# A change to a kernel

A Trainium2 kernel in raw Bass. Each change is traced through the code before it is run; then its result is given, and at the end why.

## The inputs

From the reference program:

~~~python
D_MODEL = 1024
BATCH = 1
SEQ = 1024
DEPTH = 1
HEAD_DIM = 64
N_Q_HEADS = 8
N_KV_HEADS = 2
GROUP = N_Q_HEADS // N_KV_HEADS
ATTN_WIDTH = N_Q_HEADS * HEAD_DIM
KV_WIDTH = N_KV_HEADS * HEAD_DIM
WINDOW = 128
BLOCK = 128
ROPE_THETA = 10000.0
LRU_WIDTH = D_MODEL // 2
LRU_HEADS = 8
LRU_BLOCK = LRU_WIDTH // LRU_HEADS
LRU_C = 8.0
CONV_WIDTH = 4
N_EXPERTS = 32
TOP_K = 4
D_EXPERT = D_MODEL
SWIGLU_LIMIT = 7.0
SWIGLU_ALPHA = 1.702
MOE_CHUNK = 128
NORM_EPS = 1e-6
NEG_INF = -1e30
IN_SPLITS = (ATTN_WIDTH, KV_WIDTH, KV_WIDTH, LRU_WIDTH, LRU_WIDTH, D_MODEL, D_MODEL)
IN_WIDTH = sum(IN_SPLITS)
kernel_name = "hybrid_swa_sink_rglru_moe_block"
_drawn_inputs = setup_inputs
def setup_inputs(seed: int = 0) -> dict:
    key = jax.random.key(seed)
    ks = jax.random.split(key, 24)
    f32 = jnp.float32
    nrm = lambda k, shape, scale: jax.random.normal(k, shape, f32) * scale
    a0 = jax.random.uniform(ks[9], (DEPTH, LRU_WIDTH), f32, 0.9, 0.999)
    s0 = a0 ** (1.0 / LRU_C)
    lru_lambda = jnp.log(s0) - jnp.log1p(-s0)
    return {
        "x": nrm(ks[0], (BATCH, SEQ, D_MODEL), 1.0),
        "positions": jnp.broadcast_to(jnp.arange(SEQ, dtype=jnp.int32), (BATCH, SEQ)),
        "norm_mix_g": 1.0 + nrm(ks[1], (DEPTH, D_MODEL), 0.02),
        "w_in": nrm(ks[2], (DEPTH, D_MODEL, IN_WIDTH), D_MODEL ** -0.5),
        "conv_w": nrm(ks[3], (DEPTH, CONV_WIDTH, LRU_WIDTH), CONV_WIDTH ** -0.5),
        "conv_b": nrm(ks[4], (DEPTH, LRU_WIDTH), 0.01),
        "w_rg": nrm(ks[5], (DEPTH, LRU_HEADS, LRU_BLOCK, LRU_BLOCK), LRU_BLOCK ** -0.5),
        "b_rg": nrm(ks[6], (DEPTH, LRU_WIDTH), 0.01),
        "w_ig": nrm(ks[7], (DEPTH, LRU_HEADS, LRU_BLOCK, LRU_BLOCK), LRU_BLOCK ** -0.5),
        "b_ig": nrm(ks[8], (DEPTH, LRU_WIDTH), 0.01),
        "lru_lambda": lru_lambda,
        "attn_sinks": nrm(ks[10], (DEPTH, N_Q_HEADS), 0.5),
        "w_attn_o": nrm(ks[11], (DEPTH, ATTN_WIDTH, D_MODEL), ATTN_WIDTH ** -0.5),
        "w_lru_o": nrm(ks[12], (DEPTH, LRU_WIDTH, D_MODEL), LRU_WIDTH ** -0.5),
        "w_out": nrm(ks[13], (DEPTH, D_MODEL, D_MODEL), D_MODEL ** -0.5),
        "norm_ffn_g": 1.0 + nrm(ks[14], (DEPTH, D_MODEL), 0.02),
        "w_router": nrm(ks[15], (DEPTH, D_MODEL, N_EXPERTS), D_MODEL ** -0.5),
        "b_router": nrm(ks[16], (DEPTH, N_EXPERTS), 0.01),
        "w_gate_up": nrm(ks[17], (DEPTH, N_EXPERTS, D_MODEL, 2 * D_EXPERT), D_MODEL ** -0.5),
        "b_gate_up": nrm(ks[18], (DEPTH, N_EXPERTS, 2 * D_EXPERT), 0.01),
        "w_down": nrm(ks[19], (DEPTH, N_EXPERTS, D_EXPERT, D_MODEL), D_EXPERT ** -0.5),
        "b_down": nrm(ks[20], (DEPTH, N_EXPERTS, D_MODEL), 0.01),
        "norm_final_g": 1.0 + nrm(ks[21], (D_MODEL,), 0.02),
    }
def setup_inputs(seed=0):
    import zlib
    import numpy as np
    out = dict(_drawn_inputs(seed))
    spreads = {}
    factors = {'b_rg': 22.093,
     'b_ig': 7.015,
     'attn_sinks': 8.0,
     'b_gate_up': 8.0,
     'b_down': 8.0,
     'norm_final_g': 7.556}
    for name, (base, spread) in spreads.items():
        noise = np.random.default_rng([zlib.crc32(name.encode()), seed]).standard_normal(out[name].shape)
        drawn = base * np.exp(spread * noise) if base else spread * noise
        out[name] = __import__('jax').numpy.asarray(drawn.astype(out[name].dtype))
    for name, factor in factors.items():
        out[name] = (out[name] * factor).astype(out[name].dtype)
    return out
~~~

## The kernel

This version passes the check below. Parts that the changes do not touch are left out, as marked.

~~~python
import concourse.bass as bass
from concourse import mybir
from contextlib import ExitStack
import math
SEQ, D = 1024, 1024
P = 128
NT = SEQ // P
KD = D // P
HALF = 512
N_Q, N_KV, HD = 8, 2, 64
GROUP = N_Q // N_KV
QW, KVW, LW = N_Q * HD, N_KV * HD, D // 2
LM = LW // P
CONV = 4
NE, TOPK = 32, 4
MAXS = 2 * NE
NJ = MAXS + 2
NU = 6
SLOTS = 8
TAIL = 32
QUART = P // TAIL
QC = D // QUART
UNIT = KD * HALF
SHIFT = 4
SUBS = 24
NBUF = 4
# ... lines 27 to 38 left out
NEG_INF = -1e30
# ... lines 40 to 46 left out
def hybrid_decoder_block(nc, x, positions, norm_mix_g, w_in, conv_w, conv_b, w_rg, b_rg, w_ig, b_ig,
# ... lines 48 to 52 left out
    ds = bass.ds
# ... lines 54 to 68 left out
    with ctx:
        def sb(name, shape, dt=f32):
            return ctx.enter_context(nc.sbuf_tensor(name, shape, dt))
        def sem(name):
            return ctx.enter_context(nc.semaphore(name))
        f32r = mybir.dt.float32r
        def sub_unit(n):
# ... lines 76 to 81 stand in the diff
        ring = sb("ring", [P, SLOTS * UNIT])
        at_s = next_base()
        region_s = sb("region_s", [P, LM * SEQ])
        at_a = next_base()
        region_a = sb("region_a", [P, A_COLS])
        at_m = next_base()
        region_m = sb("region_m", [P, LM * (SEQ + 3) + LM * SEQ])
        def over(name, shape, base, col):
            return nc.alloc_sbuf_tensor_at(name, shape, f32r, offset=base + 4 * col)
# ... lines 91 to 94 left out
        def half_slot(n, count=1):
            return ring[:, n * UNIT // 2:(n + count) * UNIT // 2]
# ... lines 97 to 113 left out
        wo_sb = [unit_view(half_slot(8, 2), KD), unit_view(half_slot(10, 2), KD)]
        mask_first = sb("mask_first", [P, 2 * P])[:]
        xin = unit_view(region_m[:, 0:NT * D], NT)
        xr = unit_view(region_m[:, 0:LM * (SEQ + 3)], LM)
        xc = unit_view(region_m[:, LM * (SEQ + 3):LM * (SEQ + 3) + LM * SEQ], LM)
        merged = unit_view(region_m[:, 0:KD * SEQ], KD)
        rows_g = region_m[:, 0:D]
        yrow = [region_m[:, D:2 * D], region_m[:, 3 * D:4 * D]]
# ... lines 122 to 131 stand in the diff
        at = [0]
        def take(n):
            at[0] += n
# ... lines 135 to 147 left out
        squares, ang, turn = region_a[:, 0:D], unit_view(region_a[:, D:D + NT * 32], NT), unit_view(region_a[:, D + NT * 32:D + 2 * NT * 32], NT)
        a2 = prob[0].rearrange("p h k -> p (h k)")
        at[0] = 0
        sgate = [[take(HALF) for _ in range(2)] for _ in range(2)]
        def pieces(name, count, width):
            col = at[0]
            take(count * width)
            return [over(f"{name}{n}", [P, width], at_a, col + n * width)[:] for n in range(count)]
# ... lines 156 to 162 stand in the diff
        m_lo = over("m_lo", [P, KD, SEQ], at_m, 0)
        at[0] = 0
        xb = [take(D), take(D)]
        h2 = [take(D), take(D)]
        h2T, gffn = take(D), take(D)
        logit = take(NT * NE).rearrange("p (t e) -> p t e", t=NT)
# ... lines 169 to 210 left out
        freq = sb("freq", [P, HD // 2])
        convw, convb = sb("convw", [P, CONV, LM]), sb("convb", [P, LM])
        brg, big, lam = sb("brg", [P, LM]), sb("big", [P, LM]), sb("lam", [P, LM])
        clam = sb("clam", [P, 6, LM])
        sink = sb("sink", [P, N_Q])
        ssq, rms, rinv = sb("ssq", [P, 3, NT]), sb("rms", [P, 3, NT]), sb("rinv", [P, 3, NT])
        mx, negm, sume, esink, rden = (sb(n, [P, N_Q]) for n in ("mx", "negm", "sume", "esink", "rden"))
        step_table = sb("step_table", [P, NJ], i32)
        ends = sb("ends", [P, 1], i32)
# ... lines 220 to 226 stand in the diff
            return psum[:, n * HALF:(n + count) * HALF]
        rows_tile_in = [sem(f"rows_tile_in{t}") for t in range(NT)]
        gmix_in, consts_in, small_built = sem("gmix_in"), sem("consts_in"), sem("small_built")
        ident_built, eps_built = sem("ident_built"), sem("eps_built")
        ssq_done, rms_done, rinv_done, xn_done, xT_done, hT_hi_done, hT_lo_done = (
            sem(n) for n in ("ssq_done", "rms_done", "rinv_done", "xn_done", "xT_done", "hT_hi_done", "hT_lo_done"))
        in_hi_done, in_lo_done = sem("in_hi_done"), sem("in_lo_done")
        wxr_in, wyr_in, wq_in, wkv_in, wao_in, wlo_in = (
            sem(n) for n in ("wxr_in", "wyr_in", "wq_in", "wkv_in", "wao_in", "wlo_in"))
        gates_in = [sem(f"gates_in{j}") for j in range(2)]
        wo_in = [sem(f"wo_in{j}") for j in range(2)]
        bd_in, sin_in, sin_done, clam_exp, clam_done = (sem(n) for n in ("bd_in", "sin_in", "sin_done", "clam_exp", "clam_done"))
        branch_mm, branch_out = sem("branch_mm"), sem("branch_out")
        conv_done, ix_done, expa_done, om_done, sqrt_done, scan_done, gelu_done, lru_done = (
            sem(n) for n in ("conv_done", "ix_done", "expa_done", "om_done", "sqrt_done", "scan_done", "gelu_done", "lru_done"))
        q_mm, kv_mm, rope_q_done, rope_k_done, v_done, qkT_mm, qkT_done = (
            sem(n) for n in ("q_mm", "kv_mm", "rope_q_done", "rope_k_done", "v_done", "qkT_mm", "qkT_done"))
        score_mm, score_read, negm_done, exp_done, prob_done = (
            sem(n) for n in ("score_mm", "score_read", "negm_done", "exp_done", "prob_done"))
        pT_mm, pT_done, pv_mm, oT_done = (sem(n) for n in ("pT_mm", "pT_done", "pv_mm", "oT_done"))
        gate_mm, sgate_done, merged_done = (sem(n) for n in ("gate_mm", "sgate_done", "merged_done"))
        gate_hi, gate_lo, o_hi_done, o_lo_done, ow_hi_done, o_mm = (
            sem(n) for n in ("gate_hi", "gate_lo", "o_hi_done", "o_lo_done", "ow_hi_done", "o_mm"))
        wo_hi_done, wo_lo_done, m_hi_done, m_lo_done = (sem(n) for n in ("wo_hi_done", "wo_lo_done", "m_hi_done", "m_lo_done"))
        columns_done, columns_mm = sem("columns_done"), sem("columns_mm")
        bias_in, bias_done, filled = sem("bias_in"), sem("bias_done"), sem("filled")
        wo_mm, x2_done, h2_done, h2T_mm, h2T_done, logit_mm, logit_done = (
            sem(n) for n in ("wo_mm", "x2_done", "h2_done", "h2T_mm", "h2T_done", "logit_mm", "logit_done"))
        xb_in, acc_out, h2_out = ([sem(f"{n}{q}") for q in range(2)] for n in ("xb_in", "acc_out", "h2_out"))
        gffn_in = sem("gffn_in")
        gexp_in, gexp_done, mask_done, rank_mm, slot_done, entry_built, scattered, count_mm, table_done = (
# ... lines 258 to 264 stand in the diff
        rows_in, trows_in = sem("rows_in"), sem("trows_in")
        hi_done, lo_done, sub_mm, rows_lo_done, act_lo_done = (
            sem(n) for n in ("hi_done", "lo_done", "sub_mm", "rows_lo_done", "act_lo_done"))
        sel_ready, gsig_done, glu_step, act_done, actT_mm, actT_done, y_done, added = (
            sem(n) for n in ("sel_ready", "gsig_done", "glu_step", "act_done", "actT_mm", "actT_done", "y_done", "added"))
        trowsT_mm, trowsT_done, tgate_mm, tup_mm, tgsig_done, tglu_step, tact_done, tactT_mm, tactT_done, tdown_mm, ty_done, tadded = (
            sem(n) for n in ("trowsT_mm", "trowsT_done", "tgate_mm", "tup_mm", "tgsig_done", "tglu_step", "tact_done",
                             "tactT_mm", "tactT_done", "tdown_mm", "ty_done", "tadded"))
        fin_done, stored = sem("fin_done"), sem("stored")
        dve_step, pool_step, reg_seen = sem("dve_step"), sem("pool_step"), sem("reg_seen")
# ... lines 275 to 281 left out
        def wait_reg(eng, signal, value):
            eng.wait_ge(signal, value)
            eng.sem_inc(reg_seen)
# ... lines 285 to 288 left out
        def _(sp):
# ... lines 290 to 308 left out
            with nc.allow_non_contiguous_dma("small vectors, one element per partition"):
                for dst, src in loads:
                    sp.dma_start(dst, src).then_inc(consts_in, 16)
# ... lines 312 to 331 left out
            sp.dma_start(wo_sb[0], w_out_v[:, :, 0:HALF]).then_inc(wo_in[0], 16)
            sp.wait_ge(gate_mm, KD * KD)
            sp.dma_start(wo_sb[1], w_out_v[:, :, HALF:D]).then_inc(wo_in[1], 16)
            sp.wait_ge(o_mm, 16 * KD)
            def unit(i, e):
# ... lines 337 to 340 left out
                sp.dma_start(wu[i], s_).then_inc(w_arrived[i], 16)
# ... lines 342 to 354 left out
                unit(i, 0)
            sp.wait_ge(table_done, 1)
            with sp.Fori(0, MAXS) as j:
# ... lines 358 to 364 stand in the diff
                            wait_reg(sp, tdown_mm, before + tail + 1)
                        unit(i, e_next)
                sp.nop()
            total = sp.value_load(ends[0:1, 0:1], min_val=1, max_val=MAXS)
# ... lines 369 to 375 stand in the diff
            for t in range(NT):
                sp.wait_ge(fin_done, t + 1)
                sp.dma_start(out_t[t], fin[t]).then_inc(stored, 16)
            sp.wait_ge(stored, 16 * NT)
        @block.tensor
        def _(pe):
            mm = nc.tensor.matmul
# ... lines 383 to 395 left out
            def branch(n):
# ... lines 397 to 400 left out
                if kind in ("r", "i"):
                    if kind == "r" and th == 0:
                        pe.wait_ge(conv_done, m + 1)
                    mm(bank(4 + n % 4), bd[:, "ri".index(kind), m, :], xc[:, m, toks], start=True, stop=True).then_inc(branch_mm, 1)
                    return
                hi, lo = {"x": (wxr_hi, wxr_lo), "y": (wyr_hi, wyr_lo)}[kind]
# ... lines 407 to 457 left out
            def scores(b):
# ... lines 459 to 464 left out
                for h in range(GROUP):
                    for at_, width, slot_ in keys:
                        for g in range(N_KV):
                            rows = slice(64 * g, 64 * g + 64)
# ... lines 469 to 500 left out
            def gate_piece(n):
                j, k = n // KD, n % KD
                first, final = k == 0, k == KD - 1
                hi, lo = g_hi[n % 2], g_lo[j % 2][:, k, :]
# ... lines 505 to 634 left out
            pe.sem_inc(sub_mm, NBUF)
            pe.sem_inc(tgate_mm)
            pe.sem_inc(tup_mm)
            pe.sem_inc(tdown_mm)
# ... lines 639 to 642 left out
            for q in range(4):
                last = tr(bank(0)[0:1, q * P:(q + 1) * P], tab_c[:, q:q + 1], ident[:])
            last.then_inc(columns_mm, 1)
# ... lines 646 to 658 stand in the diff
                        hi, lo = (rows_hi, rows_lo) if i < 4 else (act_hi, act_lo)
                        pe.wait_ge(hi_done, j * SUBS + n + 1)
# ... lines 661 to 685 stand in the diff
                            half = ACT_T.index(n)
                            pe.wait_ge(act_done, j * 2 + half + 1)
# ... lines 688 to 695 stand in the diff
                                for k in range(KD):
                                    last = tr(bank(7)[:, k * TAIL:(k + 1) * TAIL], rows_tg[0:TAIL, k * P:(k + 1) * P], ident[0:TAIL, 0:TAIL])
# ... lines 698 to 708 stand in the diff
                        if n == NEXT_ROWS_AT:
                            with pe.If(more > 0):
                                wait_reg(pe, rows_in, j * 16 + 32)
                                rows_turn()
                        if n == TAIL_ACT_AT:
                            with pe.If(tail > 0):
# ... lines 715 to 720 stand in the diff
                        wait_reg(pe, tactT_done, before + 1)
                        acts_of = lambda k: actT_tail[:, (k % 2) * P + TAIL * (k // 2):(k % 2) * P + TAIL * (k // 2 + 1)]
                        tail_product(bank(3)[:, QC:2 * QC], (4, 5), acts_of).then_inc(tdown_mm, 1)
                    pe.nop()
        @block.scalar
        def _(act):
# ... lines 727 to 729 left out
            def square(t):
# ... lines 731 to 733 left out
                act.activation(rms[:, 0, t:t + 1], ssq[:, 0, t:t + 1], ACT.Sqrt, bias=eps[:], scale=1.0 / D).then_inc(rms_done, 1)
# ... lines 735 to 738 left out
            def in_high(dst, src, arrived):
                act.wait_ge(arrived, 16)
                for k in range(KD):
                    act.activation(dst[:, k, :], src[:, k, :], ACT.Copy, scale=gmix[:, k:k + 1]).then_inc(in_hi_done, 1)
            def branch_copy(n):
                kind, m, th = BRANCH[n]
                act.wait_ge(branch_mm, n + 1)
                if kind in ("r", "i"):
                    dst = xr[:, m, 3 + th * HALF:3 + (th + 1) * HALF] if kind == "r" else igate[:, m, th * HALF:(th + 1) * HALF]
                    act.activation(dst, bank(4 + n % 4), ACT.Sigmoid, bias=(brg if kind == "r" else big)[:, m:m + 1]).then_inc(branch_out, 1)
                else:
                    dst = xr[:, m, 3 + th * HALF:3 + (th + 1) * HALF] if kind == "x" else lruT[:, m, th * HALF:(th + 1) * HALF]
                    act.activation(dst, bank(4 + n % 4), ACT.Copy).then_inc(branch_out, 1)
# ... lines 752 to 931 left out
            for t in range(NT):
# ... lines 933 to 938 left out
                act.activation(rms[:, 1, t:t + 1], ssq[:, 1, t:t + 1], ACT.Sqrt, bias=eps[:], scale=1.0 / D).then_inc(rms_done, 1)
# ... lines 940 to 950 left out
            def high(n, j):
                i, k0 = sub_unit(n)
                if k0 == 0:
                    wait_reg(act, w_arrived[i], j * 16 + 16)
                act.wait_ge(sub_mm, j * SUBS + n + 1)
                act.activation(w_hi[:, n % NBUF, :], place[i][:, k0 * HALF:(k0 + 2) * HALF], ACT.Copy).then_inc(hi_done, 1)
# ... lines 957 to 959 left out
            for n in range(NBUF):
# ... lines 961 to 964 left out
            total = act.value_load(ends[0:1, 0:1], min_val=1, max_val=MAXS)
            with act.Fori(0, MAXS // 2) as pair:
                for u in range(2):
                    j = pair * 2 + u
# ... lines 969 to 981 stand in the diff
                            high(n, j)
                            if n == 8:
                                sigmoid(0)
# ... lines 985 to 988 left out
                            if n == 17:
                                with act.If(tail > 0):
                                    wait_reg(act, trowsT_mm, before + 1)
                                    act.activation(rowsT_tail, bank(7)[:, 0:KD * TAIL], ACT.Copy).then_inc(trowsT_done, 1)
                            if n == 19:
                                with act.If(tail > 0):
                                    wait_reg(act, tgate_mm, before + 2)
                                    act.activation(tail_sig, bank(1)[:, 0:QC], ACT.Sigmoid, scale=ALPHA).then_inc(tgsig_done, 1)
                            if n == 20:
                                actT_out(1)
                        with act.If(tail > 0):
                            wait_reg(act, tactT_mm, before + 1)
# ... lines 1001 to 1013 left out
                        with act.If(tail > 0):
                            wait_reg(act, tdown_mm, before + 2)
                            wait_reg(act, tadded, before * 16 + 16)
# ... lines 1017 to 1019 left out
            for t in range(NT):
# ... lines 1021 to 1023 left out
                act.activation(rms[:, 2, t:t + 1], ssq[:, 2, t:t + 1], ACT.Sqrt, bias=eps[:], scale=1.0 / D).then_inc(rms_done, 1)
        @block.gpsimd
        def _(pool):
            g = nc.gpsimd
            steps = [0]
            def then(ins):
                steps[0] += 1
                ins.then_inc(pool_step, 1)
                pool.wait_ge(pool_step, steps[0])
# ... lines 1033 to 1042 left out
            for m_ in (mask[:], mask_first):
# ... lines 1044 to 1046 left out
                ins = g.affine_select(out=m_, in_=m_, compare_op=ALU.is_ge, fill=NEG_INF, base=-1,
# ... lines 1048 to 1050 left out
                else:
                    ins.then_inc(small_built, 1)
# ... lines 1053 to 1057 left out
                            pattern=[[1, P]], channel_multiplier=-1).then_inc(small_built, 1)
            for dst, pattern, mult in ((iota_e, [[1, NE]], 0), (iota_p, [[0, 1]], 1),
                                       (iota_t, [[P, NT]], 0)):
                g.iota(dst[:], pattern=pattern, base=0, channel_multiplier=mult,
# ... lines 1062 to 1069 stand in the diff
            then(g.memset(fill[:, :, 0:1], FAR))
            then(g.memset(fill[:, :, 2:3], FAR * QUART))
            tab_rows = slot_tab[0:NE * SEQ].rearrange("(n p r) w -> n p r w", p=P, r=FILL)
            for n in range(NE * SEQ // (P * FILL)):
                g.dma_start(tab_rows[n], fill[:]).then_inc(filled, 16)
            for m in range(LM):
# ... lines 1076 to 1084 stand in the diff
                g.dma_start(xb[t], x_t[t]).then_inc(xb_in[t], 16)
            g.memset(entry, 0).then_inc(pool_step, 1)
            steps[0] += 1
            pool.wait_ge(pool_step, steps[0])
            g.iota(entry[:, :, :, 0], pattern=[[P, NT], [0, TOPK]], base=0, channel_multiplier=1).then_inc(entry_built, 1)
            g.iota(entry[:, :, :, 2], pattern=[[P * QUART, NT], [0, TOPK]], base=0, channel_multiplier=QUART).then_inc(entry_built, 1)
# ... lines 1091 to 1098 left out
            pool.wait_ge(filled, 16 * (NE * SEQ // (P * FILL)))
# ... lines 1100 to 1119 left out
            def tail_rows(u, e, c):
                for q in range(QUART):
                    g.dma_start(meta_t[TAIL * q:TAIL * (q + 1), u, :],
                                quarters[ds(e * (SEQ // TAIL) + c * QUART, 1)].rearrange("a s w -> (a s) w")).then_inc(tmeta_in, 16)
            def tail_gather(u, nth):
                wait_reg(pool, tmeta_in, nth * (16 * QUART) + 16 * QUART)
                g.tensor_tensor(out=add_at[:, u:u + 1], in0=meta_t[:, u, 2:3], in1=quart[:], op=ALU.add).then_inc(add_at_done, 1)
# ... lines 1127 to 1134 left out
            for half in (slice(0, HALF), slice(HALF, 3 * QC), slice(3 * QC, D)):
                signal = tadded if half.start == 3 * QC else added
                g.dma_start(gfin[:, half], norm_final_g[None, half].to_broadcast([P, half.stop - half.start])).then_inc(signal, 16)
            pool.wait_ge(table_done, 1)
            total = pool.value_load(ends[0:1, 0:1], min_val=1, max_val=MAXS)
            _, _, tail, _, _, _, _ = load_step(pool, 0)
# ... lines 1141 to 1144 left out
            with pool.Fori(0, MAXS // 2) as pair:
                for u in range(2):
                    j = pair * 2 + u
                    with pool.If(j < total):
                        _, _, tail, before, more, t_next, _ = load_step(pool, j)
                        e_next, c_next, _, _, _, _, _ = load_step(pool, j + 1)
                        wait_reg(pool, added, j * 16 + 32)
                        wait_reg(pool, tadded, before * 16 + 16)
                        with pool.If(more > 0):
                            g.dma_start(meta[:, 1 - u, :], chunks[ds(e_next * (SEQ // P) + c_next, 1)].rearrange("a s w -> (a s) w")).then_inc(meta_in, 16)
# ... lines 1155 to 1159 left out
                            with pool.If(t_next > 0):
                                with pool.If(tail > 0):
                                    wait_reg(pool, trowsT_mm, before + 1)
# ... lines 1163 to 1165 left out
                        g.indirect_dma_start(out=acc_rows, out_offset=bass.IndirectOffsetOnAxis(ap=meta[:, u, 0:1], axis=0),
                                             in_=yrow[u], in_offset=None, bounds_check=SEQ - 1, oob_is_err=False,
                                             compute_op=ALU.add).then_inc(added, 16)
                        with pool.If(tail > 0):
                            wait_reg(pool, add_at_done, before + 1)
                            wait_reg(pool, ty_done, before + 2)
                            g.indirect_dma_start(out=acc_rows.rearrange("t (q c) -> (t q) c", q=QUART),
                                                 out_offset=bass.IndirectOffsetOnAxis(ap=add_at[:, u:u + 1], axis=0),
                                                 in_=yrow_t, in_offset=None, bounds_check=SEQ * QUART - 1, oob_is_err=False,
                                                 compute_op=ALU.add).then_inc(tadded, 16)
                        pool.nop()
        @block.vector
        def _(dve):
            v = nc.vector
            steps = [0]
            def then(ins):
                steps[0] += 1
                ins.then_inc(dve_step, 1)
                dve.wait_ge(dve_step, steps[0])
# ... lines 1185 to 1217 left out
            def conv(m):
                dve.wait_ge(branch_out, 5 + m)
                then(v.tensor_scalar(xc[:, m, :], xr[:, m, 3:3 + SEQ], convw[:, 3, m:m + 1], convb[:, m:m + 1], ALU.mult, ALU.add))
                for c in (2, 1, 0):
                    ins = v.scalar_tensor_tensor(out=xc[:, m, :], in0=xr[:, m, c:c + SEQ], scalar=convw[:, c, m:m + 1],
# ... lines 1223 to 1240 left out
            v.scalar_tensor_tensor(out=clam[:, 5, :], in0=clam[:, 4, :], scalar=-2.0 * LRU_C, in1=clam[:, 2, :],
                                   op0=ALU.mult, op1=ALU.add).then_inc(clam_done, 1)
# ... lines 1243 to 1246 left out
            for dst, quarter in ((sin, 0.0), (cos, 0.25)):
# ... lines 1248 to 1256 left out
                ins = v.tensor_scalar(dst, dst, -pi, None, ALU.max)
                if quarter:
                    ins.then_inc(sin_in, 1)
# ... lines 1260 to 1263 left out
            for m in range(LM):
# ... lines 1265 to 1268 left out
                v.scalar_tensor_tensor(out=xr[:, m, 3:3 + SEQ], in0=a2, scalar=1.0, in1=xr[:, m, 3:3 + SEQ],
                                       op0=ALU.add, op1=ALU.mult).then_inc(om_done, 1)
            for m in range(LM):
                dve.wait_ge(sqrt_done, m + 1)
                then(v.tensor_tensor(out=xr[:, m, 3:3 + SEQ], in0=xr[:, m, 3:3 + SEQ], in1=igate[:, m, :], op=ALU.mult))
                v.tensor_tensor_scan(igate[:, m, :], xc[:, m, :], xr[:, m, 3:3 + SEQ], 0.0, ALU.mult, ALU.add).then_inc(scan_done, 1)
# ... lines 1275 to 1281 left out
            def rope(b, heads, mm_done, rope_done):
# ... lines 1283 to 1295 left out
                v.tensor_tensor(out=qk[:, heads, 32:64], in0=pa, in1=pb, op=ALU.add).then_inc(rope_done, 1)
# ... lines 1297 to 1301 left out
            def score_scale(b, g):
# ... lines 1303 to 1305 left out
                v.scalar_tensor_tensor(out=prob_of(b, g), in0=bank(2 + 2 * g, 2).rearrange("p (h k) -> p h k", h=GROUP),
                                       scalar=HD ** -0.5, in1=bc((mask[:] if b else mask_first)[:, None, :], [P, GROUP, 2 * P]),
                                       op0=ALU.mult, op1=ALU.add).then_inc(score_read, 1)
            def score_max(b, g):
# ... lines 1310 to 1314 left out
                v.tensor_tensor(out=esink[:, hs], in0=sink[:, hs], in1=negm[:, hs], op=ALU.add).then_inc(negm_done, 1)
# ... lines 1316 to 1322 left out
            def gate_low(n):
                j, k = n // KD, n % KD
                dve.wait_ge(gate_hi, n + 1)
                v.scalar_tensor_tensor(out=g_lo[j % 2][:, k, :], in0=g_sb[j % 2][:, k, :], scalar=gmix[:, k:k + 1],
                                       in1=g_hi[n % 2].bitcast(f32), op0=ALU.mult, op1=ALU.subtract).then_inc(gate_lo, 1)
            def wo_low(q):
                half, cols = q // 4, slice((q % 4) * D, (q % 4 + 1) * D)
                dve.wait_ge(wo_hi_done, q + 1)
                v.tensor_tensor(out=wo_lo[half][:, cols], in0=wo_sb[half].rearrange("p k n -> p (k n)")[:, cols],
                                in1=wo_hi[half][:, cols].bitcast(f32), op=ALU.subtract).then_inc(wo_lo_done, 1)
            def weight_low(r):
                j, k, q = r // 8, r // 2 % 4, r % 2
                cols = slice(j * P, (j + 1) * P)
                dve.wait_ge(ow_hi_done, r + 1)
                v.tensor_tensor(out=(wao_lo, wlo_lo)[q][:, k, cols], in0=(wao_sb, wlo_sb)[q][:, k, cols],
                                in1=ow_hi[r % 8].bitcast(f32), op=ALU.subtract)
            def out_low(p_):
                r, th = p_ // 2, p_ % 2
                k, q = r // 2 % 4, r % 2
                dve.wait_ge(o_hi_done, p_ + 1)
                v.tensor_tensor(out=o_lo[p_ % OBUF], in0=(oT, lruT)[q][:, k, th * HALF:(th + 1) * HALF],
# ... lines 1344 to 1361 stand in the diff
            lru_out(0)
            lru_out(1)
            for s in range(1, NT + 1):
# ... lines 1365 to 1385 left out
            def merge(j, th):
# ... lines 1387 to 1392 left out
                v.tensor_tensor(out=mg, in0=mg, in1=sgate[th][1], op=ALU.add).then_inc(merged_done, 1)
# ... lines 1394 to 1429 left out
            def top(t):
                dve.wait_ge(logit_mm, t + 1)
                v.tensor_tensor(out=logit[:, t, :], in0=bank(6)[:, 0:NE], in1=brt[:], op=ALU.add).then_inc(logit_done, 1)
                dve.wait_ge(logit_done, t + 1)
                then(v.max(top_v[:, t, :], logit[:, t, :]))
                v.tensor_tensor(out=gate4[:, t, :], in0=top_v[:, t, 0:TOPK], in1=bc(top_v[:, t, 0:1], [P, TOPK]),
                                op=ALU.subtract).then_inc(gexp_in, 1)
# ... lines 1437 to 1443 left out
            def place_rows(t):
# ... lines 1445 to 1450 left out
                v.scalar_tensor_tensor(out=at_slot[:, t, :], in0=iota_e[:], scalar=float(SEQ), in1=bank(7)[:, 0:NE],
                                       op0=ALU.mult, op1=ALU.add).then_inc(rank_read, 1)
# ... lines 1453 to 1465 left out
            def merged_low(t):
                dve.wait_ge(m_hi_done, t + 1)
                v.tensor_tensor(out=m_lo[:, :, t * P:(t + 1) * P], in0=merged[:, :, t * P:(t + 1) * P],
                                in1=m_hi[t % 2][:].bitcast(f32), op=ALU.subtract).then_inc(m_lo_done, 1)
# ... lines 1470 to 1474 left out
            for t in range(NT):
                dve.wait_ge(wo_mm, t + 1)
                dve.wait_ge(xb_in[t % 2], 16 * (t // 2 + 1))
                v.tensor_tensor(out=xb[t % 2], in0=bank(2 * (t % 2), 2), in1=xb[t % 2], op=ALU.add).then_inc(x2_done, 1)
                dve.wait_ge(rms_done, NT + t + 1)
                v.reciprocal(rinv[:, 1, t:t + 1], rms[:, 1, t:t + 1]).then_inc(rinv_done, 1)
                dve.wait_ge(rinv_done, NT + t + 1)
                v.scalar_tensor_tensor(out=h2[t % 2], in0=xb[t % 2], scalar=rinv[:, 1, t:t + 1], in1=gffn,
# ... lines 1483 to 1489 stand in the diff
                if t >= 3:
                    place_rows(t - 3)
            top(NT - 2)
            place_rows(NT - 3)
            v.tensor_scalar(first_row[:, :, 0], iota_t[:], iota_p, float(-FAR), ALU.add, ALU.add)
# ... lines 1495 to 1536 left out
            then(v.tensor_tensor(out=upto, in0=upto, in1=short, op=ALU.subtract))
            then(v.scalar_tensor_tensor(out=word, in0=chunk, scalar=32.0, in1=expert, op0=ALU.mult, op1=ALU.add))
            for part, unit_ in ((short, 256.0), (upto, 512.0), (again, 32768.0)):
                then(v.scalar_tensor_tensor(out=word, in0=part, scalar=unit_, in1=word, op0=ALU.mult, op1=ALU.add))
            for part, unit_ in ((short, 65536.0), (expert, 131072.0)):
                then(v.scalar_tensor_tensor(out=word[:, now], in0=part[:, later], scalar=unit_, in1=word[:, now],
                                            op0=ALU.mult, op1=ALU.add))
            then(v.tensor_copy(ends[:], cinc[:, NE - 1:NE]))
            v.tensor_copy(step_table[0:1], word).then_inc(table_done, 1)
# ... lines 1546 to 1552 stand in the diff
                v.tensor_tensor(out=w_lo[:, n % NBUF, :], in0=place[i][:, k0 * HALF:(k0 + 2) * HALF],
                                in1=w_hi[:, n % NBUF, :].bitcast(f32), op=ALU.subtract).then_inc(lo_done, 1)
# ... lines 1555 to 1560 stand in the diff
            for n in range(NBUF):
                low(n, 0)
            with dve.Fori(0, MAXS // 2) as pair:
                for u in range(2):
                    j = pair * 2 + u
                    with dve.If(j < total):
                        _, _, tail, before, more, _, e_next = load_step(dve, j)
                        def gate_part(half):
# ... lines 1569 to 1575 stand in the diff
                                                   op0=ALU.min, op1=ALU.mult).then_inc(act_done, 1)
                        def tail_glu_part():
                            wait_reg(dve, tgsig_done, before + 1)
                            v.tensor_tensor(out=tail_glu, in0=bank(1)[:, 0:QC], in1=tail_sig, op=ALU.mult).then_inc(tglu_step, 1)
                            wait_reg(dve, tup_mm, before + 2)
                            v.tensor_scalar(tail_act, bank(0)[:, 0:QC], LIMIT + 1.0, 1.0 - LIMIT, ALU.min, ALU.max).then_inc(tglu_step, 1)
                            wait_reg(dve, tglu_step, before * 2 + 2)
                            v.scalar_tensor_tensor(out=tail_act, in0=tail_glu, scalar=GLU_LIMIT, in1=tail_act,
                                                   op0=ALU.min, op1=ALU.mult).then_inc(tact_done, 1)
                        def actT_low(half):
                            dve.wait_ge(actT_done, j * 2 + half + 1)
                            v.tensor_tensor(out=act_lo[:, half * HALF:(half + 1) * HALF], in0=bank(2 * half),
                                            in1=act_hi[:, half * HALF:(half + 1) * HALF].bitcast(f32),
                                            op=ALU.subtract).then_inc(act_lo_done, 1)
                        for n in range(NBUF, SUBS):
# ... lines 1591 to 1601 left out
                            if n == 19:
                                with dve.If(tail > 0):
                                    tail_glu_part()
                            if n == 20:
                                actT_low(1)
# ... lines 1607 to 1617 stand in the diff
                v.reciprocal(rinv[:, 2, t:t + 1], rms[:, 2, t:t + 1]).then_inc(rinv_done, 1)
                dve.wait_ge(rinv_done, 2 * NT + t + 1)
                v.scalar_tensor_tensor(out=fin[t], in0=fin[t], scalar=rinv[:, 2, t:t + 1], in1=gfin,
                                       op0=ALU.mult, op1=ALU.mult).then_inc(fin_done, 1)
_INS = ["x", "positions", "norm_mix_g", "w_in", "conv_w", "conv_b", "w_rg", "b_rg", "w_ig", "b_ig", "lru_lambda",
        "attn_sinks", "w_attn_o", "w_lru_o", "w_out", "norm_ffn_g", "w_router", "b_router", "w_gate_up", "b_gate_up",
        "w_down", "b_down", "norm_final_g"]
# ... lines 1625 to 1635 left out
    half = HD // 2
# ... lines 1637 to 1644 left out
~~~

## The check

Each version is built for the chip and then run in the instruction-level simulator with its race detector on. The run must end, and the outputs must be finite and agree with the reference within bounds. A version can fail by a data race, a semaphore race, a deadlock, NaN or inf, wrong values, a read of memory that it has not written, or a refusal by the build. The simulator fills memory that was never written with NaN and refuses most reads of bytes that still belong to an earlier tile.

## Change 1, to the kernel above

~~~diff
--- before.py
+++ after.py
@@ -76,6 +76,9 @@
             if n < 16:
                 return n // 4, 2 * (n % 4)
             return 4 + (n - 16) // 2 % 2, 4 * ((n - 16) // 4) + 2 * (n % 2)
+        def unit_end(i, j):
+            n = (3, 7, 11, 15, 21, 23)[i]
+            return j * SUBS + NBUF + n + 1
         def next_base():
             return -(-nc.sbuf_base // 32) * 32
         at_ring = next_base()
@@ -122,10 +125,11 @@
         rows_tg = region_m[:, 4 * D:5 * D]
         rowsT_tail = region_m[:, 5120:5120 + KD * TAIL]
         actT_tail = region_m[:, 5376:5376 + 2 * P]
-        sel_cur = region_m[:, 7680:7680 + P // 2].bitcast(bf16)
+        sel_cur = over("sel_cur", [P, P], at_m, 7680)[:]
+        sel_tail = over("sel_tail", [P, 9 * TAIL], at_m, 7680 + P)[:]
         igate = unit_view(region_s[:, :], LM)
         oT = unit_view(region_s[:, :], GROUP)
-        bias3 = region_s[:, 0:1536].bitcast(bf16)
+        bias2 = over("bias2", [P, 3 * HALF], at_s, 0)[:]
         place = [ring[:, (i + SHIFT) % SLOTS * UNIT:((i + SHIFT) % SLOTS + 1) * UNIT] for i in range(NU)]
         wu = [unit_view(p_, KD) for p_ in place]
         gfin = region_s[:, 3 * SEQ:4 * SEQ]
@@ -156,7 +160,7 @@
         g_hi = [over(f"g_hi{n}", [P, 2 * P], at_m, 7 * SEQ + n * 2 * P)[:] for n in range(2)]
         o_hi, o_lo = pieces("o_hi", OBUF, HALF), pieces("o_lo", OBUF, HALF)
         ow_hi = pieces("ow_hi", 2 * GROUP, P)
-        bstage = half_slot(4, 2)[:, 0:3 * D]
+        bstage = half_slot(4, 2)[:, 0:3 * HALF]
         wo_lo = [over(f"wo_lo{q}", [P, UNIT], at_ring, (4 + q) * UNIT) for q in range(2)]
         wo_hi = [over(f"wo_hi{q}", [P, UNIT], at_ring, (6 + q) * UNIT) for q in range(2)]
         m_hi = [over(f"m_hi{q}", [P, KD, P], at_s, 1536 + q * D) for q in range(2)]
@@ -220,7 +224,7 @@
         meta, meta_t = (sb(n, [P, 2, 4], i32) for n in ("meta", "meta_t"))
         add_at = sb("add_at", [P, 2], i32)
         quart = sb("quart", [P, 1], i32)
-        eq = sb("eq", [P, NE], bf16)
+        eq = sb("eq", [P, NE])
         fill = sb("fill", [P, FILL, 4], i32)
         psum = ctx.enter_context(nc.psum_tensor("psum", [P, 8 * HALF], f32))
         def bank(n, count=1):
@@ -258,7 +262,6 @@
             sem(n) for n in ("gexp_in", "gexp_done", "mask_done", "rank_mm", "slot_done", "entry_built", "scattered",
                              "count_mm", "table_done"))
         w_arrived = [sem(f"w_arrived{i}") for i in range(NU)]
-        unit_mm = [sem(f"unit_mm{i}") for i in range(NU)]
         first_built, first_meta = sem("first_built"), sem("first_meta")
         rank_read, rowsT_mm, rowsT_done, meta_in, tmeta_in, add_at_done = (
             sem(n) for n in ("rank_read", "rowsT_mm", "rowsT_done", "meta_in", "tmeta_in", "add_at_done"))
@@ -358,7 +361,7 @@
                 _, _, tail, before, more, _, e_next = load_step(sp, j)
                 with sp.If(more > 0):
                     for i in range(NU):
-                        wait_reg(sp, unit_mm[i], j + 1)
+                        wait_reg(sp, sub_mm, unit_end(i, j))
                         if i in (0, 1):
                             wait_reg(sp, (tgate_mm, tup_mm)[i], before + tail + 1)
                         if i == 4:
@@ -369,7 +372,7 @@
             _, _, _, tails, _, _, _ = load_step(sp, total)
             wait_reg(sp, added, total * 16 + 32)
             wait_reg(sp, tadded, tails * 16 + 16)
-            wait_reg(sp, unit_mm[5], total)
+            wait_reg(sp, sub_mm, unit_end(5, total - 1))
             wait_reg(sp, tdown_mm, tails + 1)
             for t in range(NT):
                 sp.dma_start(fin[t], acc_t[t]).then_inc(rows_tile_in[t], 16)
@@ -646,13 +649,16 @@
             pe.wait_ge(table_done, 1)
             total = pe.value_load(ends[0:1, 0:1], min_val=1, max_val=MAXS)
             pe.wait_ge(bias_done, 1)
-            BIAS_COL = (0, D, HALF, D + HALF, 2 * D, 2 * D + HALF)
             with pe.Fori(0, MAXS) as j:
                 with pe.If(j < total):
                     _, _, tail, before, more, _, _ = load_step(pe, j)
-                    def bias(dst, i, c, width, rows):
-                        return mm(dst, sel_cur[0:96, 0:rows], bias3[0:96, BIAS_COL[i] + c:BIAS_COL[i] + c + width],
-                                  start=False, stop=True)
+                    def bias(dst, i, c, width, rows, first):
+                        half, at_ = ((0, 0), (1, 0), (0, HALF), (1, HALF), (0, D), (1, D))[i]
+                        part_ = slice(64 * half, 64 * half + 64)
+                        return mm(dst, sel_cur[part_, 0:rows], bias2[part_, at_ + c:at_ + c + width], start=first, stop=not first)
+                    def bias_pair(i):
+                        bias(bank(i), i, 0, HALF, P, True)
+                        bias(bank(i + 1), i + 1, 0, HALF, P, True)
                     def piece(n):
                         i, k0 = sub_unit(n)
                         buf = n % NBUF
@@ -661,25 +667,30 @@
                         for q in range(2):
                             ks = slice((k0 + q) * P, (k0 + q + 1) * P)
                             wh = w_hi[:, buf, q * HALF:(q + 1) * HALF]
-                            mm(bank(i), hi[:, ks], wh, start=(k0 + q == 0), stop=False)
+                            mm(bank(i), hi[:, ks], wh, start=False, stop=False)
                             mm(bank(i), lo[:, ks], wh, start=False, stop=False)
                         pe.wait_ge(lo_done, j * SUBS + n + 1)
                         for q in range(2):
                             last = mm(bank(i), hi[:, (k0 + q) * P:(k0 + q + 1) * P], w_lo[:, buf, q * HALF:(q + 1) * HALF],
-                                      start=False, stop=False)
+                                      start=False, stop=(k0 + q == KD - 1))
                         last.then_inc(sub_mm, 1)
-                        if k0 + 2 == KD:
-                            if i == 0:
-                                pe.wait_ge(sel_ready, j + 1)
-                            bias(bank(i), i, 0, HALF, P).then_inc(unit_mm[i], 1)
                     def tail_product(dst, units, stat_of):
                         for k in range(KD):
                             for q in range(QUART):
                                 i, c = units[q // 2], QC * (q % 2)
-                                mm(dst[TAIL * q:TAIL * (q + 1), :], stat_of(k), wu[i][:, k, c:c + QC], start=(k == 0), stop=False)
-                        for q in range(QUART):
-                            last = bias(dst[TAIL * q:TAIL * (q + 1), :], units[q // 2], QC * (q % 2), QC, TAIL)
+                                last = mm(dst[TAIL * q:TAIL * (q + 1), :], stat_of(k), wu[i][:, k, c:c + QC],
+                                          start=False, stop=(k == KD - 1))
                         return last
+                    def tail_bias_pair(q):
+                        for half in range(2):
+                            part_, c = slice(64 * half, 64 * half + 64), (3 + 2 * half - q) * TAIL
+                            mm(bank(1 - half)[:, 0:QC], sel_tail[part_, c:c + P], bias2[part_, QC * q:QC * (q + 1)],
+                               start=(q == 0), stop=False)
+                    def tail_bias_down(q):
+                        return mm(bank(3)[:, QC:2 * QC], sel_tail[:, (3 - q) * TAIL:(3 - q) * TAIL + P],
+                           bias2[:, D + QC * q:D + QC * (q + 1)], start=(q == 0), stop=False)
+                    pe.wait_ge(sel_ready, j + 1)
+                    bias_pair(0)
                     pe.wait_ge(rows_lo_done, j + 1)
                     for n in range(SUBS):
                         if n in ACT_T:
@@ -688,8 +699,9 @@
                             for k in range(4):
                                 last = tr(bank(2 * half)[:, k * P:(k + 1) * P], act_rows[half][:, k * P:(k + 1) * P], ident[:])
                             last.then_inc(actT_mm, 1)
-                        if n == 12:
+                        if n == 8:
                             wait_reg(pe, ty_done, before + 1)
+                            bias_pair(2)
                         if n == TAIL_ROWS_AT:
                             with pe.If(tail > 0):
                                 wait_reg(pe, trows_in, before * 16 + 16)
@@ -698,11 +710,14 @@
                                 last.then_inc(trowsT_mm, 1)
                         if n == 16:
                             pe.wait_ge(y_done, j * 2 + 1)
+                            bias_pair(4)
                         if n in (16, 20):
                             pe.wait_ge(act_lo_done, j * 2 + (n - 16) // 4 + 1)
                         if n == TAIL_GU_AT:
                             with pe.If(tail > 0):
                                 wait_reg(pe, trowsT_done, before + 1)
+                                for q in range(QUART):
+                                    tail_bias_pair(q)
                                 rows_of = lambda k: rowsT_tail[:, k * TAIL:(k + 1) * TAIL]
                                 tail_product(bank(1)[:, 0:QC], (0, 2), rows_of).then_inc(tgate_mm, 1)
                                 tail_product(bank(0)[:, 0:QC], (1, 3), rows_of).then_inc(tup_mm, 1)
@@ -715,6 +730,8 @@
                                 wait_reg(pe, tact_done, before + 1)
                                 for half in range(2):
                                     last = tr(bank(3)[:, half * P:(half + 1) * P], tail_act[:, half * P:(half + 1) * P], ident[:])
+                                for q in range(2):
+                                    last = tail_bias_down(q)
                                 last.then_inc(tactT_mm, 1)
                         piece(n)
                     with pe.If(tail > 0):
@@ -969,13 +986,13 @@
                     with act.If(j < total):
                         _, _, tail, before, more, _, _ = load_step(act, j)
                         def sigmoid(half):
-                            act.wait_ge(unit_mm[2 * half], j + 1)
+                            act.wait_ge(sub_mm, unit_end(2 * half, j))
                             act.activation(gsig[half], bank(2 * half), ACT.Sigmoid, scale=ALPHA).then_inc(gsig_done, 1)
                         def actT_out(half):
                             act.wait_ge(actT_mm, j * 2 + half + 1)
                             act.activation(act_hi[:, half * HALF:(half + 1) * HALF], bank(2 * half), ACT.Copy).then_inc(actT_done, 1)
                         def output(half):
-                            act.wait_ge(unit_mm[4 + half], j + 1)
+                            act.wait_ge(sub_mm, unit_end(4 + half, j))
                             act.activation(yrow[u][:, half * HALF:(half + 1) * HALF], bank(4 + half), ACT.Copy,
                                            scale=meta[:, u, 1:2].bitcast(f32)).then_inc(y_done, 1)
                         for n in range(NBUF, SUBS):
@@ -1062,8 +1079,8 @@
                        allow_small_or_imprecise_dtypes=True).then_inc(small_built, 1)
             for q in range(QUART):
                 then(g.memset(quart[TAIL * q:TAIL * (q + 1), :], q))
-            then(g.memset(eq[0:96, :], 0.0))
-            for q in range(3):
+            then(g.memset(eq[:], 0.0))
+            for q in range(QUART):
                 then(g.affine_select(out=eq[32 * q:32 * q + 32, :], in_=eq[32 * q:32 * q + 32, :], compare_op=ALU.not_equal,
                                      fill=1.0, base=0, pattern=[[-1, NE]], channel_multiplier=1))
             then(g.memset(fill[:], 0))
@@ -1076,9 +1093,10 @@
                 pool.wait_ge(branch_out, BRANCH.index(("i", m, 1)) + 1)
                 g.tensor_tensor(out=igate[:, m, :], in0=igate[:, m, :], in1=xc[:, m, :], op=ALU.mult).then_inc(ix_done, 1)
             pool.wait_ge(o_mm, 16 * KD)
-            for q in range(3):
-                g.dma_start(bstage[32 * q:32 * q + 32, 0:2 * D], b_gate_up[0]).then_inc(bias_in, 16)
-                g.dma_start(bstage[32 * q:32 * q + 32, 2 * D:3 * D], b_down[0]).then_inc(bias_in, 16)
+            for q in range(QUART):
+                c = q // 2
+                g.dma_start(bstage[32 * q:32 * q + 32, 0:D], b_gate_up[0][:, c * D:(c + 1) * D]).then_inc(bias_in, 16)
+                g.dma_start(bstage[32 * q:32 * q + 32, D:D + HALF], b_down[0][:, c * HALF:(c + 1) * HALF]).then_inc(bias_in, 16)
             pool.wait_ge(merged_done, 2 * KD)
             g.dma_start(gffn, norm_ffn_g[0][None, :].to_broadcast([P, D])).then_inc(gffn_in, 16)
             for t in range(2):
@@ -1344,18 +1362,17 @@
                                 in1=o_hi[p_ % OBUF].bitcast(f32), op=ALU.subtract).then_inc(o_lo_done, 1)
             def bias_part(j):
                 if j == 0:
-                    dve.wait_ge(bias_in, 96)
-                    then(v.tensor_scalar(bstage[0:96, D:2 * D], bstage[0:96, D:2 * D], 1.0, None, ALU.add))
-                    then(v.tensor_copy(bias3[0:96, :], bstage[0:96, :]))
+                    dve.wait_ge(bias_in, 128)
+                    then(v.tensor_scalar(bstage[64:P, 0:D], bstage[64:P, 0:D], 1.0, None, ALU.add))
                 if j == 1:
-                    then(v.tensor_tensor(out=bstage[0:96, :], in0=bstage[0:96, :], in1=bias3[0:96, :], op=ALU.subtract))
+                    then(v.tensor_copy(bias2, bstage))
                 if j == 2:
-                    v.tensor_copy(bias3[32:64, :], bstage[32:64, :])
-                    then(v.tensor_copy(bias3[64:96, :], bstage[64:96, :]))
-                if j == 3:
-                    then(v.tensor_tensor(out=bstage[64:96, :], in0=bstage[64:96, :], in1=bias3[64:96, :], op=ALU.subtract))
-                if j == 4:
-                    v.tensor_copy(bias3[64:96, :], bstage[64:96, :]).then_inc(bias_done, 1)
+                    for q in (1, 3):
+                        rows = slice(32 * q, 32 * q + 32)
+                        ins = v.tensor_tensor(out=bias2[rows], in0=bstage[rows], in1=bias2[rows].bitcast(f32), op=ALU.subtract)
+                        if q == 1:
+                            then(ins)
+                    ins.then_inc(bias_done, 1)
                     dve.wait_ge(bias_done, 1)
             rope_kv(0)
             rope_q(0)
@@ -1483,7 +1500,7 @@
                                        op0=ALU.mult, op1=ALU.mult).then_inc(h2_done, 1)
                 if t + 2 < NT:
                     merged_low(t + 2)
-                if 1 <= t <= 5:
+                if 1 <= t <= 3:
                     bias_part(t - 1)
                 if t >= 2:
                     top(t - 2)
@@ -1546,7 +1563,10 @@
             dve.wait_ge(table_done, 1)
             total = dve.value_load(ends[0:1, 0:1], min_val=1, max_val=MAXS)
             def selector(e):
-                v.tensor_copy(sel_cur[0:96, :], eq[0:96, ds(e, 1)].to_broadcast([96, P])).then_inc(sel_ready, 1)
+                v.tensor_copy(sel_cur, eq[:, ds(e, 1)].to_broadcast([P, P]))
+                for rows, c in ((slice(0, 64), 3 * TAIL), (slice(64, P), 5 * TAIL)):
+                    ins = v.tensor_copy(sel_tail[rows, c:c + TAIL], eq[rows, ds(e, 1)].to_broadcast([64, TAIL]))
+                ins.then_inc(sel_ready, 1)
             def low(n, j):
                 i, k0 = sub_unit(n)
                 dve.wait_ge(hi_done, j * SUBS + n + 1)
@@ -1555,6 +1575,7 @@
             def rows_low():
                 v.tensor_tensor(out=rows_lo[:], in0=bank(6, 2), in1=rows_hi[:].bitcast(f32),
                                 op=ALU.subtract).then_inc(rows_lo_done, 1)
+            then(v.memset(sel_tail.bitcast(f32), 0.0))
             selector(0)
             dve.wait_ge(rowsT_done, 1)
             rows_low()
@@ -1569,7 +1590,7 @@
                             dve.wait_ge(gsig_done, j * 2 + half + 1)
                             v.tensor_tensor(out=glu[half], in0=bank(2 * half), in1=gsig[half], op=ALU.mult).then_inc(glu_step, 1)
                         def up_part(half):
-                            dve.wait_ge(unit_mm[2 * half + 1], j + 1)
+                            dve.wait_ge(sub_mm, unit_end(2 * half + 1, j))
                             v.tensor_scalar(act_rows[half], bank(2 * half + 1), LIMIT + 1.0, 1.0 - LIMIT, ALU.min, ALU.max).then_inc(glu_step, 1)
                             dve.wait_ge(glu_step, j * 4 + 2 * half + 2)
                             v.scalar_tensor_tensor(out=act_rows[half], in0=glu[half], scalar=GLU_LIMIT, in1=act_rows[half],
@@ -1607,11 +1628,10 @@
                         with dve.If(more > 0):
                             dve.wait_ge(rowsT_done, j + 2)
                             rows_low()
+                            wait_reg(dve, sub_mm, unit_end(4, j))
+                            selector(e_next)
                             for n in range(NBUF):
                                 low(n, j + 1)
-                            wait_reg(dve, unit_mm[5], j + 1)
-                            wait_reg(dve, tdown_mm, before + tail + 1)
-                            selector(e_next)
                         dve.nop()
             for t in range(NT):
                 dve.wait_ge(rms_done, 2 * NT + t + 1)
~~~

### Trace

1. The diff, hunk by hunk.
 - `unit_end(i, j)` is new arithmetic over `sub_mm`.
 - `sel_cur` becomes float32r, region_m columns 7680..7807. `sel_tail` is new, columns 7808..8095. `bias3` (bf16) becomes `bias2` (float32r, region_s 0..1535).
 - `bstage` shrinks to 1536 columns, and `eq` becomes fp32.
 - The `unit_mm` semaphores go. SP, ACT and DVE waits on them become `sub_mm` waits.
 - PE: each unit's bias becomes its first matmuls (`bias_pair(0)`, `(2)` at n=8, `(4)` at n=16). Tail biases go to banks 1, 0 and 3.
 - Pool: `eq` is built on four quadrants, with eight bias DMAs.
 - DVE: `bias_part` takes three steps, `selector` fills two tiles, a memset is added, and `selector(e_next)` moves.

2. Does `unit_end` name the right piece? Units 0..3 end at n=3, 7, 11, 15. For n=16..23, `4 + (n - 16) // 2 % 2` gives 4,4,5,5,4,4,5,5 and k0 gives 0,2,0,2,4,6,4,6. Unit 4 ends at 21 and unit 5 at 23. `pe.sem_inc(sub_mm, NBUF)` starts the count at 4, so piece n of trip j brings it to 24j+4+n+1. At j=0, unit 0 ends at 8; at j=1, unit 5 ends at 52. Both match, and the count only rises from PE. At the end SP waits for `unit_end(5, total - 1)`, the last piece. No early pass exists.

3. Do the accumulation groups stay whole? `bias` uses `start=first` with first True, and all later products use start=False. By the Trainium skill's PSUM page, a starting matmul clears the bank's bits on the quadrants written. It writes 512 columns on 128 partitions, so every element then accumulates. No other start touches banks 0/1 between `bias_pair(0)` and their ends at n=3 and 7, nor banks 2/3 from n=8 to 15. Banks 4/5 start at 16 and end at 21 and 23. Groups are intact.

4. Are those banks free when the bias starts?
 - Banks 0/1: PE waits `sel_ready` j+1. In trip j-1 DVE issues the selector after `actT_low`, `up_part` and the tail reads. ACT's reads precede through `actT_done` and `tgsig_done`, on which DVE waits. The DVE queue is strict FIFO by the skill's TensorE page.
 - Bank 2: its last reader is `actT_low(1)` of trip j-1, at n=20, before the same selector.
 - Bank 3: the tail output is read by ACT. `wait_reg(pe, ty_done, before + 1)` moves with the bias to n=8 and precedes `bias_pair(2)`.
 - Banks 4/5: the `y_done` wait at n=16 stands before `bias_pair(4)`, and unit 5 had no other printed wait before.

 Every new bank start stands behind its drain.

5. Can the earlier `ty_done` wait deadlock? ACT's tail output of trip j-1 stands after its n loop. It needs `tdown_mm` of j-1, already issued by PE, and `tadded` of the preceding tail, which Pool reaches without PE's n=8. ACT enters trip j's `high(4..)` only after it. No cycle.

6. Main bias operands. DMAs for q=0,1 put `b_gate_up` columns 0..1023 on partitions 0..63; q=2,3 put the up half on 64..127. `b_down` halves go to columns 1024..1535 likewise. Eight DMAs at 16 give 128, as awaited. The +1 goes to `bstage[64:P, 0:D]`, the up half. After the copy, quadrants 1 and 3 are replaced by `bstage - bias2`, so each 64-row half holds high and low. `eq` has an identity in every quadrant, so column e selects both. The pairs (0,0),(1,0),(0,512),(1,512),(0,1024),(1,1024) match units gate, up, gate, up, down, down. Values agree. In the last step q=1 passes through `then`, and q=3 signals `bias_done`.

7. Tail windows. Expert columns sit at 96..127 for rows 0..63 and at 160..191 for rows 64..127. Gate starts at (3-q)·32: q=0 gives local 0..31, q=3 gives 96..127. Up starts at (5-q)·32: q=0 at 160 gives local 0..31, ending at 288, exactly 9·32; q=3 at 64 gives 96..127. Both use bias columns 256q. For down, q=0 starts at 96 and hits local 0..31 and 64..95 (output quarters 0 and 2). q=1 starts at 64 and hits 32..63 and 96..127 (quarters 1 and 3), with columns 1024 and 1280. All four are covered by two matmuls. Only q=0 starts; the rest add zeros elsewhere.

8. Does the start in bank 3 destroy the transposes in columns 0..255? The skill says only bits are cleared, not data, so ACT still reads them. `tactT_mm` now fires after the bias matmuls, so ACT does not meet a PE write there. The later product adds in columns 256..511. In banks 0/1, all tail bias comes before the gate product and `tgate_mm`, so ACT's read of bank 1 meets only bank 0 writes.

9. Do the 64-row operands at partitions 0 and 64 clash in one bank? In each pair they go to different banks: i and i+1, or 1 and 0. A given bank sees one row half for all its bias matmuls, then full-height products that share rows with them. This avoids the skill's different-row-tile hazard.

10. Is `selector(e_next)` early for its readers? It waits for piece 21 of trip j. `bias_pair(4)` at n=16 precedes that, so `sel_cur` is safe. `sel_tail` is last read by `tail_bias_down` before piece `TAIL_ACT_AT`, whose value is left out. A value up to 21 is ordered by this wait; 22 or 23 would need the `rowsT_done` wait. DVE makes `tact_done` at its n=19, so 20 or 21 is feasible. This stays the riskiest access, without a shown fault.

11. Initial contents and space. `then(v.memset(sel_tail.bitcast(f32), 0.0))` completes before the copies, and no matmul sees it before `sel_ready`. The three copies are in one FIFO, the last signalling. 8096 is below region_m's 8204 columns. Some other users of 7808..8095 during routing are in omitted lines; the memset is after `table_done`. `bias2` ends at 1536, where `m_hi` begins. Could zeros written as fp32 be refused for a float32r matmul? The Trainium skill does not say; zero needs no rounding.

12. Does moving `low(n, j + 1)` behind the piece-21 wait stall anything? PE needs `low` up to 23 of trip j, which is already issued. PE reaches 23, then waits `sel_ready` j+2, which DVE supplies. No cycle.

13. Weighing: counts, groups, windows and bank drains close. What remains is the `sel_tail` overwrite, closed by `wait_reg(dve, sub_mm, unit_end(4, j))` if the hidden position is at most 21, and the fp32 memset under a float32r name. Neither shows a fault in printed lines, so the forecast is a pass.

Verdict before the run: it passes the check (chance of passing: 70 in 100).

### Result

The version passed the check. It also gave the right result on a Trainium2 chip.

## Why change 1 passed

A near version failed with a data race:

~~~text
PsumBankConflict: PSUM bank conflict (core 0): Activation READ(psum) and the earlier PE WRITE(psum) both use PSUM bank 3, partitions 0-31, and nothing orders them: the earlier instruction is PE instruction #3254 and engine Activation is only synchronized with PE instructions through #3252.
Prior Instruction I-4120 :  PE Matmult out=[dt.float32@psum_set+1792:[[4096, 128], [1, 256]]] in=[dt.float32r@bias2_71_set+1280:[[1536, 128], [1, 256]], dt.float32r@sel_tail_70_set+64:[[288, 128], [1, 128]]] start_tensor_calc=False stop_tensor_calc=False tile_size=(128, 128) tile_position=(0, 0) 
[cut]
~~~

From that version to this one:

~~~diff
--- before.py
+++ after.py
@@ -688,5 +688,5 @@
                                start=(q == 0), stop=False)
                     def tail_bias_down(q):
-                        mm(bank(3)[:, QC:2 * QC], sel_tail[:, (3 - q) * TAIL:(3 - q) * TAIL + P],
+                        return mm(bank(3)[:, QC:2 * QC], sel_tail[:, (3 - q) * TAIL:(3 - q) * TAIL + P],
                            bias2[:, D + QC * q:D + QC * (q + 1)], start=(q == 0), stop=False)
                     pe.wait_ge(sel_ready, j + 1)
@@ -731,7 +731,7 @@
                                 for half in range(2):
                                     last = tr(bank(3)[:, half * P:(half + 1) * P], tail_act[:, half * P:(half + 1) * P], ident[:])
+                                for q in range(2):
+                                    last = tail_bias_down(q)
                                 last.then_inc(tactT_mm, 1)
-                                for q in range(2):
-                                    tail_bias_down(q)
                         piece(n)
                     with pe.If(tail > 0):
~~~

The tightest place is PSUM bank 3 in the tail. PE transposes `tail_act` into columns 0 to 255, and the new `tail_bias_down` writes columns 256 to 511 of the same bank. ACT starts on `wait_reg(act, tactT_mm, before + 1)`; its read is in left-out lines and is likely the copy of the transposes.

The near version put `last.then_inc(tactT_mm, 1)` on the last transpose and issued both bias matmuls after it. The message names the second one. Output offset 1792 is 3·512 + 256, `bias2` offset 1280 is D + 256, and `sel_tail` offset 64 is (3 - 1)·32, so q = 1. ACT was synchronized through #3252 and the write is #3254, which fits two bias matmuls behind the signalled instruction.

Here `return mm(...)` and `last = tail_bias_down(q)` put the signal on the q = 1 matmul. The Trainium skill says PE matmuls complete in program order, so both writes and both transposes precede it. The later down product stands behind `wait_reg(pe, tactT_done, before + 1)`.

The deciding rule is in the message and the skill's PSUM page: two engines may not meet in one bank and quadrant, even at disjoint columns. The clear at q = 0 removes only bits, so the transposed data survives for ACT.

The trace in hindsight. The forecast was right. Step 8 decided it: "`tactT_mm` now fires after the bias matmuls". It did not name the `tactT_done` wait that holds back the later product.

Step 9 is false in "A given bank sees one row half for all its bias matmuls". Bank 1 takes partitions 64 to 127 from the main bias and 0 to 63 from the tail bias, and bank 0 the reverse. In banks 0 and 1 each group keeps to one half, with full-height products and PE's `act_done` or `sel_ready` wait between the groups. Bank 3 takes partitions 64 to 127 from the main bias, but `tail_bias_down` reads all 128 partitions, so its matmuls are full height.

Step 4's "Every new bank start" is too wide: it lists no tail start in banks 0, 1 or 3.

Step 10 rested on the left-out `TAIL_ACT_AT`. The pass settles that doubt for the simulator, and it settles the float32r memset of step 11. The separate chip run gave the right result.

To carry over. When matmuls are added to a PSUM bank and quadrant that another engine is about to read, check that what releases the reader follows from an increment on the last of them, on a later PE matmul or on a PE drain behind them, or that PE waits for the read before it issues them, even if their columns are disjoint from the columns read.
